# A change to a kernel

A Trainium2 kernel in Tile. Each change is traced through the code before it is run; then its result is given, and at the end why.

## The inputs

From the reference program:

~~~python
D_MODEL = 1024
BATCH = 1
SEQ = 128
DEPTH = 1
DEC_BATCH = 1
DEC_SEQ = 2048
PAST_LEN = 128
GRID_W = 64
N_MIXERS = 2
HGRN_EXPAND = 128
HGRN_HEADS = D_MODEL // HGRN_EXPAND
HGRN_DK = HGRN_EXPAND
HGRN_DV = D_MODEL // HGRN_HEADS
CHUNK = 32
N_HGRN = (DEPTH + N_MIXERS - 1) // N_MIXERS
N_CONV = DEPTH // N_MIXERS
CONV_W = 3
D_FF = 2816
N_MOD = 6
EPS = 1e-6
kernel_name = "hybrid_hgrn2_shortconv_dit_step"
_drawn_inputs = setup_inputs
def setup_inputs(seed: int = 0) -> dict:
    key = jax.random.key(seed)
    ks = jax.random.split(key, 22)
    hk = HGRN_HEADS * HGRN_DK
    hv = HGRN_HEADS * HGRN_DV
    def nrm(k, shape, scale):
        return jax.random.normal(k, shape, jnp.float32) * scale
    return {
        "x_prompt": nrm(ks[0], (BATCH, SEQ, D_MODEL), 1.0),
        "x_sample": nrm(ks[1], (DEC_BATCH, DEC_SEQ, D_MODEL), 1.0),
        "state_hgrn": nrm(ks[2], (DEC_BATCH, N_HGRN, 2, HGRN_HEADS, HGRN_DK, HGRN_DV), 0.5),
        "c": nrm(ks[3], (DEC_BATCH, D_MODEL), 1.0),
        "c_ctx": nrm(ks[4], (D_MODEL,), 1.0),
        "ada_w": nrm(ks[5], (DEPTH, D_MODEL, N_MOD * D_MODEL), 0.5 * D_MODEL ** -0.5),
        "ada_b": nrm(ks[6], (DEPTH, N_MOD * D_MODEL), 0.02),
        "norm_mix_w": 1.0 + nrm(ks[7], (DEPTH, D_MODEL), 0.05),
        "norm_ffn_w": 1.0 + nrm(ks[8], (DEPTH, D_MODEL), 0.05),
        "hgrn_w_in": nrm(ks[9], (N_HGRN, D_MODEL, 3 * hk + 2 * hv), D_MODEL ** -0.5),
        "hgrn_lower_bounds": nrm(ks[10], (2, N_HGRN + 1, hk), 0.1),
        "hgrn_gnorm_w": 1.0 + nrm(ks[11], (N_HGRN, HGRN_DV), 0.05),
        "hgrn_w_out": nrm(ks[12], (N_HGRN, hv, D_MODEL), hv ** -0.5),
        "sconv_w_in": nrm(ks[13], (N_CONV, D_MODEL, 3 * D_MODEL), D_MODEL ** -0.5),
        "sconv_conv_w": nrm(ks[14], (N_CONV, CONV_W, D_MODEL), CONV_W ** -0.5),
        "sconv_conv_b": nrm(ks[15], (N_CONV, D_MODEL), 0.01),
        "sconv_w_out": nrm(ks[16], (N_CONV, D_MODEL, D_MODEL), D_MODEL ** -0.5),
        "ffn_w_up": nrm(ks[17], (DEPTH, D_MODEL, 2 * D_FF), D_MODEL ** -0.5),
        "ffn_conv_w": nrm(ks[18], (DEPTH, CONV_W, D_FF), CONV_W ** -0.5),
        "ffn_conv_b": nrm(ks[19], (DEPTH, D_FF), 0.01),
        "ffn_w_down": nrm(ks[20], (DEPTH, D_FF, D_MODEL), D_FF ** -0.5),
        "final_norm_w": 1.0 + nrm(ks[21], (D_MODEL,), 0.05),
    }
def setup_inputs(seed=0):
    import zlib
    import numpy as np
    out = dict(_drawn_inputs(seed))
    spreads = {}
    factors = {'state_hgrn': 8.0, 'norm_ffn_w': 4.145, 'hgrn_gnorm_w': 5.545, 'ffn_conv_b': 26.512}
    for name, (base, spread) in spreads.items():
        noise = np.random.default_rng([zlib.crc32(name.encode()), seed]).standard_normal(out[name].shape)
        drawn = base * np.exp(spread * noise) if base else spread * noise
        out[name] = __import__('jax').numpy.asarray(drawn.astype(out[name].dtype))
    for name, factor in factors.items():
        out[name] = (out[name] * factor).astype(out[name].dtype)
    return out
~~~

## The kernel

This version passes the check below. Parts that the changes do not touch are left out, as marked.

~~~python
import bisect
import math
from contextlib import ExitStack
import concourse.bass as bass
import concourse.tile as tile
from concourse import mybir
from concourse.masks import make_identity
from concourse._compat import with_exitstack
F32 = mybir.dt.float32
F16 = mybir.dt.float16
U32 = mybir.dt.uint32
AF = mybir.ActivationFunctionType
ALU = mybir.AluOpType
PSUM = bass.MemoryType.PSUM
DRAM = bass.MemoryType.DRAM
P = 128
D = 1024
KT = D // P
HEADS = 8
NLAT = 2048
NCTX = 128
NTOK = NLAT + NCTX
NCB = 22
ROW = 64
EPS = 1e-6
WS = 64.0
IWS = 1.0 / WS
PIECES = [(0, 512), (512, 512), (1024, 512), (1536, 512), (2048, 128)]
CTX = 4
PV_ADAB = 0
PV_NM = 48
PV_NF = 56
PV_FW = 64
PV_LB = 72
PV_GN = 104
PV_CW = 105
PV_CB = 171
PV_C = 193
PV_N = 209
class Probe:
    def __init__(self, born, size):
        self.born = self.last = born
        self.size = size
    def __getitem__(self, _):
        return self
    def __getattr__(self, name):
        if name.startswith("__"):
            raise AttributeError(name)
        return lambda *a, **k: self
class Count:
    def __init__(self, clock):
        self.clock = clock
    def __getattr__(self, name):
        if name.startswith("__"):
            raise AttributeError(name)
        def op(*args, **kw):
            self.clock[0] += 1
            todo = [*args, *kw.values()]
            while todo:
                t = todo.pop()
                if isinstance(t, Probe):
                    t.last = self.clock[0]
                elif isinstance(t, (list, tuple)):
                    todo.extend(t)
        return op
class Counts:
    def __init__(self, clock):
        self.vector = self.scalar = self.tensor = self.gpsimd = self.sync = Count(clock)
CONST = {"I32", "I16", "ones", "mh", "pv", "gw64", "cws", "mod", "wmod", "g64"}
BASE = 16512
GRAIN = 512
TINY = 32
ARENA = 415 * 512
TINIES = 3 * 1024
NEVER = 1 << 60
AGE = 400
TRIES = 60
def nbytes(shape, dt):
    return math.prod(shape[1:]) * (2 if dt == F16 else 4)
def place(tiles, far):
    at = [0] * len(tiles)
    for grain, lo, hi, some in (
            (TINY, 0, TINIES, [i for i, t in enumerate(tiles) if t.size <= 256]),
            (GRAIN, TINIES, ARENA, [i for i, t in enumerate(tiles) if t.size > 256])):
        slots = (hi - lo) // grain
        size = lambda i: -(-tiles[i].size // grain)
        age = lambda i: tiles[i].last - tiles[i].born
        some.sort(key=lambda i: (age(i) < NEVER // 2, size(i) != 11, age(i) <= AGE,
                                 -min(size(i), 16), tiles[i].born))
        tries = 0
        while True:
            lives = [[] for _ in range(slots)]
            bad = None
            for i in some:
                t, n = tiles[i], size(i)
                packed = age(i) > AGE or n == 11
                room = []
                for lv in lives:
                    j = bisect.bisect(lv, (t.born, 0))
                    before = t.born - lv[j - 1][1] + 1 if j else NEVER
                    after = lv[j][0] - t.last + 1 if j < len(lv) else NEVER
                    room.append(min(before, after, far))
                best, where = 0, -1
                for st in (1 if n < 2 or n > 8 else 2 if n < 3 else 4, 1):
                    for s in range(0, slots - n + 1, st):
                        if room[s] > best:
                            g = min(room[s : s + n])
                            if g > best:
                                best, where = g, s
                                if packed or g == far:
                                    break
                    if where >= 0:
                        break
                if where < 0:
                    bad = i
                    break
                for lv in lives[where : where + n]:
                    bisect.insort(lv, (t.born, t.last))
                at[i] = lo + where * grain
            if bad is None:
                break
            tries += 1
            if tries > TRIES:
                return None
            some.remove(bad)
            some.insert(0, bad)
    return at
@with_exitstack
def backbone_kernel(ctx: ExitStack, tc: tile.TileContext, **io):
    nc = tc.nc
    ps = ctx.enter_context(tc.tile_pool(name="ps", bufs=4, space=PSUM))
    dr = ctx.enter_context(tc.tile_pool(name="dr", bufs=1, space=DRAM))
    clock = [0]
    tiles = []
    keep = []
    def probe(shape, dt, tag):
        tiles.append(Probe(clock[0], nbytes(shape, dt)))
        if tag in CONST:
            tiles[-1].born = 0
            keep.append(tiles[-1])
        return tiles[-1]
    def no_probe(shape, *_):
        return Probe(0, 0)
    stages(Counts(clock), probe, no_probe, no_probe, **io)
    for t in keep:
        t.last = NEVER
    at = next(a for a in (place(tiles, far) for far in (600, 300, 200, 100, 50, 20)) if a)
    arena = ctx.enter_context(nc.sbuf_tensor([P, ARENA // 4], F32))
    base = int(arena.addr) if hasattr(arena, "addr") else BASE
    uid = [0, 0]
    def tl(shape, dt, tag):
        uid[0] += 1
        assert nbytes(shape, dt) == tiles[uid[0] - 1].size
        return nc.alloc_sbuf_tensor_at(f"{tag}_{uid[0]}", shape, dt,
                                       offset=base + at[uid[0] - 1])[:]
    def pt(shape, tag, dt=F32):
        uid[1] += 1
        return ps.tile(shape, dt, tag=tag, name=f"{tag}_p{uid[1]}", bufs=4)
    def drt(shape, dt, tag):
        return dr.tile(shape, dt, tag=tag, name=tag)
    stages(nc, tl, pt, drt, **io)
def stages(nc, tl, pt, drt, xT, adaH, adaT, pvec, w_in, w_out, w_up, w_down, state, yT, st_out):
    V = nc.vector
    A = nc.scalar
    T = nc.tensor
    G = nc.gpsimd
    rt = tl
    def eight(group, shape, dt):
        return lambda k: tl(shape, dt, "x8")
    I32 = tl([P, P], F32, "I32")
    if not isinstance(I32, Probe):
        make_identity(nc, I32)
    I16 = tl([P, P], F16, "I16")
# ... lines 174 to 185 left out
        G.affine_select(out=mk[sl, 0], in_=mk[sl, 0], compare_op=ALU.is_ge, fill=0.0,
                        base=0, pattern=[[1, 64]], channel_multiplier=-1)
        G.affine_select(out=mk[sl, 1], in_=mk[sl, 1], compare_op=ALU.is_ge, fill=0.0,
                        base=0, pattern=[[-1, 64]], channel_multiplier=1)
# ... lines 190 to 199 left out
    for i in range(2):
        V.tensor_tensor(lbx[:, :, i], lbv[:, :, i], lbm, ALU.subtract)
    A.activation(lbx, lbx, AF.Exp)
    V.tensor_tensor(lbm, lbx[:, :, 0], lbx[:, :, 1], ALU.add)
    V.reciprocal(lbm, lbm)
    V.tensor_tensor(lbm, lbm, lbx[:, :, 0], ALU.mult)
    c0 = tl([P, 2, 8], F32, "c0")
    c1 = tl([P, 2, 8], F32, "c1")
    V.tensor_scalar(c0, lbm, 0.5, 0.5, ALU.mult, ALU.add)
    V.tensor_scalar(c1, lbm, -0.5, 0.5, ALU.mult, ALU.add)
    A.activation(cst, pv[:, PV_C : PV_C + 16].rearrange("p (s k) -> p s k", s=2), AF.Silu)
    gw64 = tl([P, 1], F32, "gw64")
    V.tensor_scalar_mul(gw64, pv[:, PV_GN : PV_GN + 1], WS)
    cws = tl([P, 66], F32, "cws")
    V.tensor_scalar_mul(cws, pv[:, PV_CW : PV_CW + 66], IWS)
    mod = tl([P, 48, 2], F32, "mod")
    def ada_add(j0, j1, acc):
        V.tensor_tensor(
            mod[:, j0:j1], acc,
            pv[:, PV_ADAB + j0 : PV_ADAB + j1].unsqueeze(2).to_broadcast([P, j1 - j0, 2]),
            ALU.add)
    def broadcast_c():
        out = []
        for i in range(2):
            t = rt([P, D], F32, "wp")
            for j in range(2):
                dg = rt([P, 4, P], F32, "sg")
                V.tensor_tensor(dg, I32.unsqueeze(1).to_broadcast([P, 4, P]),
                                cst[:, i, 4 * j : 4 * j + 4].unsqueeze(2)
                                .to_broadcast([P, 4, P]), ALU.mult)
                A.activation(t[:, j * 512 : (j + 1) * 512], spread(dg, 512, "sc"), AF.Copy)
            out.append(t)
        return out
    def ada_half(i, j0):
        pr = pt([2, 512], "pj")
        for k in range(KT):
            raw = rt([P, 512], F32, ("op", "qb", "kvb")[k % 3])
# ... lines 237 to 241 left out
        row = rt([2, 512], F32, "SB")
        A.activation(row, pr, AF.Copy)
        pc = pt([P, 4, 2], "sc")
        for k in range(4):
            T.transpose(pc[:, k], row[:, k * P : (k + 1) * P], I32[:2, :2])
        ada_add(j0, j0 + 4, pc)
        yield
    def ada_one(j, tag="wr"):
        raw = rt([P, D], F32, tag)
        i = j - 4 if j < 8 else j - 12
        nc.sync.dma_start(raw, adaT[i * P : (i + 1) * P, :])
        for s in range(2):
            junk = rt([P, D], F16, "og" if tag == "wr" else "SB")
            V.scalar_tensor_tensor(junk, raw, 1.0, cs[s], ALU.mult, ALU.mult,
                                   accum_out=mod[:, j, s : s + 1])
    wmod = tl([P, 2, 8, 2], F32, "wmod")
    def norm_scale(i, col, chunk, k0=0, k1=KT):
        V.scalar_tensor_tensor(
            wmod[:, i, k0:k1], mod[:, 8 * chunk + k0 : 8 * chunk + k1], 1.0,
            pv[:, col + k0 : col + k1].unsqueeze(2).to_broadcast([P, k1 - k0, 2]),
            ALU.add, ALU.mult)
    def rstd_diag(pss, n, tag):
        nb = n // P
        r = tl([P, 4], F32, "rs")
        V.tensor_scalar(r[:, :nb], pss[:, :nb], 1.0 / D, EPS, ALU.mult, ALU.add)
        r2 = tl([P, 4], F32, "rs2")
        G.tensor_tensor(r2[:, :nb], r[:, :nb], mh[:, :nb], ALU.pow)
        dg = rt([P, 4, P], F32, tag)
        V.tensor_tensor(dg[:, :nb], I32.unsqueeze(1).to_broadcast([P, nb, P]),
                        r2[:, :nb].unsqueeze(2).to_broadcast([P, nb, P]), ALU.mult)
        return dg
    def spread(dg, n, bank):
        bc = pt([P, 512], bank)
        for j in range(n // P):
            T.matmul(bc[:, j * P : (j + 1) * P], ones, dg[:, j], start=True, stop=True)
        return bc
    def norm(xs, n, tags, dtag, eng, finish, bank="sc"):
        acc = rt([P, 512], F32, tags[2])
        A.activation(acc[:, :n], xs[0][:, :n], AF.Square)
        for k in range(1, KT):
            sq = rt([P, 512], F32, tags[k % 2])
            A.activation(sq[:, :n], xs[k][:, :n], AF.Square)
            eng.tensor_tensor(acc[:, :n], acc[:, :n], sq[:, :n], ALU.add)
        yield
        pss = pt([P, 4], bank)
        for j in range(n // P):
            T.matmul(pss[:, j : j + 1], acc[:, j * P : (j + 1) * P], ones[:, 0:1],
                     start=True, stop=True)
        dg = rstd_diag(pss, n, dtag)
        yield
        finish(spread(dg, n, bank))
    norms = []
    def begin(g):
        next(g)
        norms.append(g)
    def tick():
        for g in list(norms):
            if next(g, 0) == 0:
                norms.remove(g)
    def modulated(xs, bc, n, i, chunk, s, alloc, ttag, ks=range(KT), pool=()):
        hs = []
        for k in ks:
            t = rt([P, 512], F32, ttag[k % len(ttag)])
            V.scalar_tensor_tensor(t[:, :n], xs[k][:, :n], wmod[:, i, k, s : s + 1],
                                   bc[:, :n], ALU.mult, ALU.mult)
# ... lines 307 to 309 left out
            if k in pool:
                A.activation(t[:, :n], t[:, :n], AF.Identity, bias=sh)
                G.tensor_tensor(h[:, 1, :], t[:, :n], h[:, 0, :], ALU.subtract)
            else:
                V.scalar_tensor_tensor(h[:, 1, :], t[:, :n], sh, h[:, 0, :],
                                       ALU.add, ALU.subtract)
            hs.append(h)
        return hs
    def load_w(src, dsthi, dstlo, scale=WS):
        raw = rt([P, D], F32, "wr")
        nc.sync.dma_start(raw, src)
        r3 = raw.rearrange("p (k c) -> p k c", c=P)
        if isinstance(scale, float):
            A.activation(dsthi, r3, AF.Copy, scale=scale)
        else:
            A.activation(dsthi, r3, AF.Identity, scale=scale)
        V.scalar_tensor_tensor(dstlo, r3, scale, dsthi, ALU.mult, ALU.subtract)
    def mm3(out, whl, hhl, n, first, last):
        T.matmul(out, whl[0], hhl[:, 0, :n], start=first, stop=False)
        T.matmul(out, whl[0], hhl[:, 1, :n], start=False, stop=False)
        T.matmul(out, whl[1], hhl[:, 0, :n], start=False, stop=last)
    H = {}
    XS = {}
    def load_x(p):
        t0, n = PIECES[p]
        XS[p] = []
        if p == CTX:
            xc = rt([P, KT, n], F32, "wr")
            get = lambda k: xc[:, k]
        else:
            get = eight(("even", "odd", "lv", "lv")[p], [P, 512], F32)
        for k in range(KT):
            x = get(k)
            nc.sync.dma_start(x[:, :n], xT[k * P : (k + 1) * P, t0 : t0 + n])
            XS[p].append(x)
    POOL = [(), (), (2, 4, 6), (2, 4, 6), (2, 4, 6)]
    def norm1_out(p, bc, ks=range(KT)):
        n = PIECES[p][1]
        def alloc(k):
            if n == 512:
                return tl([P, 2, 512], F16, "H")
            return tl([P, 2, n], F16, "Hc")
        H.setdefault(p, []).extend(
            modulated(XS[p], bc, n, 0, 0, int(p == CTX), alloc,
                      ["SB", "oT", "SB", "og"] if POOL[p] else ["SB"], ks,
                      pool=POOL[p]))
    def norm1(p, eng):
        begin(norm(XS[p], PIECES[p][1], SQ3, "o16", eng, lambda bc: norm1_out(p, bc)))
    SQ = ["o16", "oT", "og", "SB"]
    SQ3 = ["o16", "oT", "og"]
    def blk(t):
        return t.rearrange("p (b h c) -> p b h c", h=2, c=32)
    def half(t):
        return t.rearrange("p (b h c) -> p b h c", h=2, c=64)
    def qtr(t):
        return t.rearrange("p (b h g c) -> p b h g c", h=2, g=2, c=32)
    PC = {}
    spill = {}
    WT = {}
    def head_qf(hd, i):
        w = rt([P, 2, KT, P], F16, "wp")
        load_w(w_in[hd, i], w[:, 0], w[:, 1])
        WT.setdefault(hd, ([], []))[0].append(w)
    def head_vg(hd):
        wvg = WT[hd][1]
        wvg.extend(rt([P, KT, 2 * P], F16, "wp") for _ in range(2))
        for i in range(2):
            load_w(w_in[hd, 3 + i], wvg[0][:, :, i * P : (i + 1) * P],
                   wvg[1][:, :, i * P : (i + 1) * P])
    def head_weights(hd):
        for i in range(3):
            head_qf(hd, i)
        head_vg(hd)
    def qf_mm(hd, p, i, pj, ks):
        n = PIECES[p][1]
        w = WT[hd][0][i]
        for k in ks:
            mm3(pj[:, :n], (w[:, 0, k], w[:, 1, k]), H[p][k], n, k == 0, k == KT - 1)
    def qf_out(hd, p, i, pj):
        n = PIECES[p][1]
        small = n != 512
# ... lines 391 to 400 left out
        A.activation(ft, ft, AF.Identity, bias=c0[:, d, hd : hd + 1],
                     scale=c1[:, d, hd : hd + 1])
    def project_qf(hd, p, i):
        pj = pt([P, 512], "pj")
        qf_mm(hd, p, i, pj, range(KT))
        qf_out(hd, p, i, pj)
# ... lines 407 to 457 left out
    def unit1a(hd, p, u):
# ... lines 459 to 467 left out
        W = rt([P, 2, 256], F32, "W")
# ... lines 469 to 489 left out
            def bc32(t, g):
                return t[:, :nb, :, g].to_broadcast([P, nb, 2, 32])
# ... lines 492 to 546 left out
    def unit2(hd, p, u):
# ... lines 548 to 571 left out
        SF = un["SF"] = st["SF"]
# ... lines 573 to 625 left out
    def turn(hd, p):
        nb = PIECES[p][1] // P
        n = nb * P
        o16 = PC[hd, p]["o16"]
        pT = pt([P, 2, 512], "sc", F16)
        for i in range(2):
            for j in range(nb):
                c = slice(j * P, (j + 1) * P)
                T.transpose(pT[:, i, c], o16[:, i, c], I16)
        oT = rt([P, 2, 512], F16, "oT")
        A.activation(oT[:, :, :n], pT[:, :, :n], AF.Copy)
        sp = drt([P, 2, n], F16, f"sp{hd}_{p}")
        nc.sync.dma_start(sp, oT[:, :, :n])
        spill[hd, p] = sp
    def back(hd, p):
        st = PC[hd, p]
        if p == CTX - 1:
            SB = rt([P, 4, P], F32, "SB")
# ... lines 644 to 649 left out
        for j in range(3, -1, -1):
            dst = SB[:, j - 1] if j > 0 else (SBn[:, 3] if p > 0 else None)
            if dst is not None:
                V.scalar_tensor_tensor(dst, SB[:, j], D128[:, j], kvb[:, j * P : (j + 1) * P],
                                       ALU.mult, ALU.add)
    def back_out(hd, p):
        st = PC[hd, p]
        op, qb, SB = st["op"], st["qb"], st["SB"]
        po = pt([P, 512], "sc")
        for j in range(3, -1, -1):
            c = slice(j * P, (j + 1) * P)
            T.matmul(po[:, c], qb[:, c], SB[:, j], start=True, stop=True)
        V.tensor_tensor(op, po, op, ALU.add)
        norm_gate(hd, p)
    def scan_steps(hd):
# ... lines 665 to 691 left out
    NSEG = 8
    before, mid, after = {}, {}, {}
    for hd in range(HEADS):
        for i, lists in enumerate(scan_steps(hd)):
            for todo, items in zip((before, mid, after), lists):
                todo.setdefault(hd * NSEG + i, []).extend(items)
    def run(items):
        for f, *args in items:
            f(*args)
    a0, a1, a2 = (ada_half(i, j0) for i, j0 in enumerate((8, 0, 12)))
    bcs = []
    next(a0), next(a0)
    load_x(0)
    g0 = norm(XS[0], 512, SQ3, "o16", V, bcs.append)
    cs = broadcast_c()
    next(a0)
    norm_scale(0, PV_NM, 1, 0, 4)
    next(g0)
    next(a1)
    next(g0)
    next(a1)
    next(g0, 0)
    next(a1)
    for i in range(3):
        head_qf(0, i)
    norm1_out(0, bcs[0], range(4))
    pj0 = [pt([P, 512], "pj") for _ in range(3)]
    for k in range(4):
        for i in range(3):
            qf_mm(0, 0, i, pj0[i], (k,))
        if k == 1:
            for j in range(4, 8):
                ada_one(j, "wp")
            ada_add(4, 8, mod[:, 4:8])
            next(a2), next(a2), next(a2)
            norm_scale(0, PV_NM, 1, 4, 8)
    norm1_out(0, bcs[0], range(4, KT))
# ... lines 729 to 739 left out
    for hd in range(HEADS):
        for p in range(CTX):
            for part in range(2):
                i = hd * NSEG + 2 * p + part
                run(before[i])
                if i < 2:
                    tick()
                else:
                    project_qf(hd, p, 2 * part)
                    tick()
                run(mid.get(i, []))
                if part == 1:
                    project_vg(hd, p)
                elif i > 0:
                    project_qf(hd, p, 1)
                if (p, part) == (3, 1):
                    for i3 in range(3):
                        project_qf(hd, CTX, i3)
# ... lines 758 to 761 left out
                if i in (1, 3, 5):
                    if i == 3:
                        load_x(3)
                    norm1((i + 3) // 2, V)
                if hd > 0 and nada[0] < 48:
                    ada_one(nada[0])
                    nada[0] += 1
    ada_add(16, 48, mod[:, 16:48])
    norm_scale(1, PV_NF, 4)
    g64 = tl([P, 2, 8, 2], F32, "g64")
    for i, chunk in enumerate((2, 5)):
        V.tensor_scalar_mul(g64[:, i], mod[:, 8 * chunk : 8 * chunk + 8], IWS)
    Z7 = ("B11", "B21", "B22", "T1", "T2", "T3", "T4")
    HN = 256
    X = {}
    TT = {}
    OG = {}
    xsp = {}
    def load_res(p):
        t0, n = PIECES[p]
        X[p] = tl([P, KT, n], F32, "X")
        for m in range(KT):
            nc.sync.dma_start(X[p][:, m], xT[m * P : (m + 1) * P, t0 : t0 + n])
    def load_og(p, heads):
        n = PIECES[p][1]
        for k in heads:
            t = tl([P, 2, n], F16, "og2")
            nc.sync.dma_start(t, spill[k, p])
            OG[p, k] = t
    wo = []
    def load_wo(m):
        w = tl([P, 2, KT, P], F16, "wo")
        load_w(w_out[m], w[:, 0], w[:, 1], gw64)
        wo.append(w)
    def project(p, heads, ms=range(KT)):
        n = PIECES[p][1]
        s = int(p == CTX)
        for m in ms:
            pj = pt([P, 512], "pj")
            for k in heads:
                mm3(pj[:, :n], (wo[m][:, 0, k], wo[m][:, 1, k]), OG[p, k], n,
                    k == heads[0], k == heads[-1])
            x = X[p][:, m]
            V.scalar_tensor_tensor(x, pj[:, :n], g64[:, 0, m, s : s + 1], x, ALU.mult, ALU.add)
    def keep(p):
        n = PIECES[p][1]
        xsp[p] = drt([P, KT, n], F32, f"xsp{p}")
        for i in range(0, KT, 2):
            nc.sync.dma_start(xsp[p][:, i : i + 2], X[p][:, i : i + 2])
    def split(dst, src, scale=None):
        A.activation(dst[0], src, AF.Copy)
        V.tensor_tensor(dst[1], src, dst[0], ALU.subtract)
    def operands(p, x):
        TT[p] = {}
        def half2(z, src):
            t = TT[p][z] = tl([P, 2, 4, HN], F16, "T")
            split((t[:, 0], t[:, 1]), src)
        b11, b12, b21, b22 = (x[:, 4 * k : 4 * k + 4, HN * j : HN * j + HN]
                              for k in range(2) for j in range(2))
        half2("B11", b11)
# ... lines 822 to 824 left out
        eng = G if p > 1 else V
        eng.tensor_tensor(b11, b12, b11, ALU.subtract)
        eng.tensor_tensor(b12, b22, b12, ALU.subtract)
        eng.tensor_tensor(b22, b22, b11, ALU.subtract)
        eng.tensor_tensor(b21, b21, b22, ALU.subtract)
        yield
        half2("T1", b11)
# ... lines 832 to 836 left out
        half2("T4", b21)
    def norm2(p):
        x = X[p]
        n = PIECES[p][1]
        s = int(p == CTX)
        keep(p)
        def finish(bc):
            for k in range(KT):
                V.scalar_tensor_tensor(x[:, k], x[:, k], wmod[:, 1, k, s : s + 1], bc[:, :n],
                                       ALU.mult, ALU.mult)
                A.activation(x[:, k], x[:, k], AF.Identity, bias=mod[:, 24 + k, s : s + 1])
                if k == 3:
                    yield
            yield
            if p == CTX:
                TT[p] = tl([P, 2, KT, n], F16, "T")
                split((TT[p][:, 0], TT[p][:, 1]), x)
            else:
                yield from operands(p, x)
        def steps():
            bc = []
            yield from norm([x[:, k] for k in range(KT)], n, ["s", "s", "s"], "s", V, bc.append)
            yield from finish(bc[0])
        begin(steps())
    USP = {}
    def quad(cb, i):
        w = {}
        WQ[cb, i] = w
        def part(z, src):
            t = w[z] = tl([P, 2, 512], F16, "w7")
            A.activation(t[:, 0], src, AF.Copy, scale=WS)
            V.scalar_tensor_tensor(t[:, 1], src, WS, t[:, 0], ALU.mult, ALU.subtract)
        raw = []
        for j in range(2):
            raw.append(tl([P, D], F32, "r"))
            nc.sync.dma_start(raw[j], w_up[cb + j, i])
        yield
        a11, a12, a21, a22 = (raw[j][:, 512 * k : 512 * k + 512]
                              for j in range(2) for k in range(2))
        s1, s2, s3, s4 = (tl([P, 512], F32, "s") for _ in range(4))
        G.tensor_tensor(s1, a21, a22, ALU.add)
        G.tensor_tensor(s2, s1, a11, ALU.subtract)
        G.tensor_tensor(s3, a11, a21, ALU.subtract)
        G.tensor_tensor(s4, a12, s2, ALU.subtract)
        yield
        for z, src in (("A11", a11), ("A12", a12), ("A22", a22), ("A21", a21), ("S1", s1),
                       ("S2", s2), ("S3", s3), ("S4", s4)):
            part(z, src)
            yield
    WQ = {}
    PROD = {1: ("A11", "B11", "A", True), 2: ("A12", "B21", "B", True),
            6: ("S2", "T2", "A", False), 5: ("S1", "T1", "C", True),
            7: ("S3", "T3", "A", False), 3: ("S4", "B22", "C", False),
            4: ("A22", "T4", "A", False)}
    def product(q, i, w, T7):
        za, zb, bank, first = PROD[i]
        if first:
            q[bank] = pt([P, 512], "pj" if bank == "A" else "sc")
        out = q[bank][:, :HN]
        wt, tt = w[za], T7[zb]
        for k in range(4):
            ks = slice(k * P, k * P + P)
            for n, (a, b) in enumerate(((0, 0), (0, 1), (1, 0))):
                T.matmul(out, wt[:, a, ks], tt[:, b, k], start=first and k == 0 and n == 0,
                         stop=i in (2, 3, 4) and k == 3 and n == 2, skip_group_check=True)
        sc = q["scale"]
        (c11, c12), (c21, c22) = ([m[:, HN * j : HN * j + HN] for j in range(2)] for m in q["out"])
        def add(dst, src):
            V.scalar_tensor_tensor(dst, src, sc, dst, ALU.mult, ALU.add)
        if i == 1:
            A.activation(c11, out, AF.Copy, scale=sc)
        elif i == 2:
            add(c11, out)
        elif i == 6:
            A.activation(c12, out, AF.Copy, scale=sc)
        elif i == 7:
            A.activation(c22, out, AF.Copy, scale=sc)
            add(c22, q["C"][:, :HN])
        elif i == 3:
            add(c12, out)
        elif i == 4:
            A.activation(c21, out, AF.Copy, scale=sc)
    def conv(cols, p, n):
        for cb, y, a in cols:
            A.activation(y, a, AF.Identity, bias=pv[:, PV_CB + cb : PV_CB + cb + 1],
                         scale=cws[:, 22 + cb : 23 + cb])
        yield
        row = ROW if p != CTX else n
        for cb, y, a in cols:
            y3 = y.rearrange("p (r c) -> p r c", c=row)
            a3 = a.rearrange("p (r c) -> p r c", c=row)
            V.scalar_tensor_tensor(y3[:, :, 1:], a3[:, :, : row - 1], cws[:, cb : cb + 1],
                                   y3[:, :, 1:], ALU.mult, ALU.add)
            V.scalar_tensor_tensor(y3[:, :, : row - 1], a3[:, :, 1:], cws[:, 44 + cb : 45 + cb],
                                   y3[:, :, : row - 1], ALU.mult, ALU.add)
        yield
    ZU = ("B11", "B21", "T1", "T3", "T2", "T4", "B22")
    UD = {p: drt([P, 7, 2, NCB // 2, HN], F16, f"ud{p}") for p in range(CTX)}
    UC = drt([P, NCB, 2, NCTX], F16, "uc")
    pending = []
    def post(n=1):
        for _ in range(n):
            for g in pending[:3]:
                if next(g, 0) == 0:
                    pending.remove(g)
    def gate(cb, p, qa, qg):
        y = tl([P, 2, 2, HN], F32, "y")
        flat = y.rearrange("p j h c -> p (j h c)")
        yield from conv([(cb + j, flat[:, 512 * j : 512 * j + 512], qa["out"][j])
                         for j in range(2)], p, 512)
        A.activation(flat, flat, AF.Silu)
        yield
        V.tensor_tensor(flat, flat, qg["tile"], ALU.mult)
        yield
        u = tl([P, 7, 2, HN], F16, "u")
        def part(z, src):
            split((u[:, z : z + 2, 0], u[:, z : z + 2, 1]), src)
        t13 = tl([P, 2, HN], F32, "t")
        G.tensor_tensor(t13[:, 0], y[:, 0, 1], y[:, 0, 0], ALU.subtract)
        G.tensor_tensor(t13[:, 1], y[:, 1, 1], y[:, 0, 1], ALU.subtract)
        t24 = tl([P, 2, HN], F32, "t")
        G.tensor_tensor(t24[:, 0], y[:, 1, 1], t13[:, 0], ALU.subtract)
        G.tensor_tensor(t24[:, 1], y[:, 1, 0], t24[:, 0], ALU.subtract)
        part(0, y[:, :, 0])
        yield
        split((u[:, 6, 0], u[:, 6, 1]), y[:, 1, 1])
        yield
        part(2, t13)
        yield
        yield
        part(4, t24)
        nc.sync.dma_start(UD[p][:, :, :, cb // 2], u)
    def up(cb, p):
        qa, qg = ({"scale": s, "tile": tl([P, 2 * 512], F32, "c7")} for s in (1.0, IWS))
        for q in (qa, qg):
            q["out"] = [q["tile"][:, 512 * j : 512 * j + 512] for j in range(2)]
        for i in (1, 2, 6, 5, 7, 3, 4):
            while any(PROD[i][0] not in WQ.get((cb, j), {}) for j in range(2)):
                post()
            product(qa, i, WQ[cb, 0], TT[p])
            product(qg, i, WQ[cb, 1], TT[p])
            post()
            tick()
        pending.append(gate(cb, p, qa, qg))
    def gate_ctx(cb, pa, pg):
        n = NCTX
        y = tl([P, n], F32, "y")
        g = tl([P, n], F32, "y")
        A.activation(g, pg, AF.Copy, scale=IWS)
        yield from conv([(cb, y, pa)], CTX, n)
        A.activation(y, y, AF.Silu)
        yield
        G.tensor_tensor(y, y, g, ALU.mult)
        u = tl([P, 2, n], F16, "u")
        yield
        split((u[:, 0], u[:, 1]), y)
        nc.sync.dma_start(UC[:, cb], u)
    def up_ctx(cb):
        n = NCTX
        for j in range(2):
            pa, pg = pt([P, 512], "pj"), pt([P, 512], "pj")
            for pp, i in ((pa, 0), (pg, 1)):
                for k in range(KT):
                    wt = WQ[cb, i][("A11", "A12", "A21", "A22")[2 * j + k // 4]]
                    ks = slice(k % 4 * P, k % 4 * P + P)
                    mm3(pp[:, :n], (wt[:, 0, ks], wt[:, 1, ks]), TT[CTX][:, :, k], n,
                        k == 0, k == KT - 1)
            pending.append(gate_ctx(cb + j, pa[:, :n], pg[:, :n]))
            post()
    KP = NCB // 2
    MP = KT // 2
    RD = {}
    DW = [{} for _ in range(MP)]
    XD = {}
    UT = {}
    def load_rd(i):
        RD[i] = {}
        for j in range(2):
            m = 2 * i + j
            src = (w_down[:, :, m * P : (m + 1) * P]
                   .rearrange("(k h) p c -> h p k c", h=2))
            for h in range(2):
                r = RD[i]["A%d%d" % (j + 1, h + 1)] = tl([P, KP, P], F32, "rawd")
                nc.sync.dma_start(r, src[h])
    def part(i, z, src):
        t = DW[i][z] = tl([P, 2, KP, P], F16, "wd")
        A.activation(t[:, 0], src, AF.Copy, scale=WS)
        V.scalar_tensor_tensor(t[:, 1], src, WS, t[:, 0], ALU.mult, ALU.subtract)
    def blocks_down(i):
        load_rd(i)
        for z in ("A11", "A12", "A21", "A22"):
            part(i, z, RD[i][z])
            yield
    def sums_down(i):
        a11, a12, a21, a22 = (RD[i][z] for z in ("A11", "A12", "A21", "A22"))
        V.tensor_tensor(a22, a21, a22, ALU.add)
        part(i, "S1", a22)
        yield
        V.tensor_tensor(a21, a11, a21, ALU.subtract)
        part(i, "S3", a21)
        yield
        V.tensor_tensor(a11, a22, a11, ALU.subtract)
        part(i, "S2", a11)
        yield
        V.tensor_tensor(a12, a12, a11, ALU.subtract)
        part(i, "S4", a12)
        yield
    def load_xd(p, j, h, n=HN):
        x = tl([P, MP, n], F32, "x")
        for i in range(MP):
            XD[p, 2 * i + j, h] = x[:, i]
            nc.sync.dma_start(x[:, i], xsp[p][:, 2 * i + j, h * HN : h * HN + n])
    def load_uc():
        UT[CTX] = []
        for k in range(2):
            t = tl([P, NCB // 2, 2, NCTX], F16, "U")
            nc.sync.dma_start(t, UC[:, KP * k : KP * k + KP])
            UT[CTX].extend(t[:, i] for i in range(KP))
    def down_ctx(i):
        n = NCTX
        for j in range(2):
            m = 2 * i + j
            pd = pt([P, 512], "pj")
            for cb in range(NCB):
                w = DW[i]["A%d%d" % (j + 1, cb % 2 + 1)]
                mm3(pd[:, :n], (w[:, 0, cb // 2], w[:, 1, cb // 2]), UT[CTX][cb], n,
                    cb == 0, cb == NCB - 1)
            x = XD[CTX, m, 0]
            V.scalar_tensor_tensor(x, pd[:, :n], g64[:, 1, m, 1:2], x, ALU.mult, ALU.add)
    def load_ut(p, z):
        UT[p, z] = []
        for b in range(2):
            t = tl([P, KP, HN], F16, "U")
            nc.sync.dma_start(t, UD[p][:, ZU.index(z), b])
            UT[p, z].append(t)
    BANK = {}
    def down(p, n):
        za, zb, bank, first = PROD[n]
        for i in range(MP):
            if first and i % 2 == 0:
                BANK[bank, i // 2] = pt([P, 2, HN], "sc" if bank == "B" else "pj")
            while za not in DW[i]:
                post()
            get = lambda b: BANK[b, i // 2][:, i % 2]
            out = get(bank)
            w = DW[i][za]
            for k in range(KP):
                for q, (a, b) in enumerate(((0, 0), (0, 1), (1, 0))):
                    T.matmul(out, w[:, a, k], UT[p, zb][b][:, k],
                             start=first and i % 2 == 0 and k == 0 and q == 0,
                             stop=n in (2, 3, 4) and k == KP - 1 and q == 2,
                             skip_group_check=True)
            for src, j, h in {1: (("A", 0, 0),), 2: (("B", 0, 0),), 6: (("A", 0, 1),),
                              5: (("C", 1, 1),), 7: (("A", 1, 1),), 3: (("C", 0, 1),),
                              4: (("A", 1, 0),)}[n]:
                m = 2 * i + j
                x = XD[p, m, h]
                V.scalar_tensor_tensor(x, get(src), g64[:, 1, m, 0:1], x, ALU.mult, ALU.add)
            post()
            tick()
    def final_norm(p, h, n, bank="sc"):
        xs = [XD[p, m, h] for m in range(KT)]
        def finish(bc):
            t0 = PIECES[p][0] + h * HN
            r = tl([P, n], F32, "n")
            A.activation(r, bc[:, :n], AF.Copy)
            for m in range(KT):
                x = xs[m]
                w = pv[:, PV_FW + m : PV_FW + m + 1]
                V.scalar_tensor_tensor(x, x, w, r, ALU.mult, ALU.mult)
                nc.sync.dma_start(yT[m * P : (m + 1) * P, t0 : t0 + n], x)
        begin(norm(xs, n, ["n", "n", "n"], "n", V, finish, bank))
    EARLY = list(range(HEADS - 1))
    LATE = [HEADS - 1]
    ALL = EARLY + LATE
# ... lines 1112 to 1119 left out
            run(before.get(step, []))
            project(p, EARLY, (2 * i,))
            run(mid.get(step, []))
            project(p, EARLY, (2 * i + 1,))
            run(after.get(step, []))
            step += 1
    run(mid.get(step, []))
    load_og(2, ALL)
    load_res(2)
    for m in range(KT):
        project(2, ALL, (m,))
        tick()
        if m == 0:
            for p in (0, 1):
                load_og(p, LATE)
                project(p, LATE)
        if m in (1, 4):
            norm2(m // 4)
        if m == 5:
            load_og(3, ALL)
            load_res(3)
            load_og(CTX, ALL)
            load_res(CTX)
    pending.extend([quad(0, 0), quad(0, 1)])
    for m in range(KT):
        project(3, ALL, (m,))
        project(CTX, ALL, (m,))
        tick()
        if m == 1:
            norm2(2)
        if m > 1:
            post(2)
    post(20)
    norm2(3)
    norm2(CTX)
    for cb in range(0, NCB, 2):
        last = cb + 2 == NCB
        for p in range(CTX):
            up(cb, p)
            if p == 1 and cb:
                up_ctx(cb)
            if not last and p in (1, 2):
                pending.append(quad(cb + 2, p - 1))
            if last and p < 2:
                pending.append(blocks_down(p))
            if last and p == 2:
                load_uc()
                for j in range(2):
                    load_xd(CTX, j, 0, NCTX)
        if cb == 0:
            up_ctx(cb)
    pending.extend([blocks_down(2), blocks_down(3)])
    for i in range(MP):
        pending.append(sums_down(i))
    for i in range(MP):
        while "A22" not in DW[i]:
            post()
        down_ctx(i)
        tick()
        post(2)
        if i == 3:
            load_ut(0, PROD[1][1])
            load_xd(0, 0, 0)
    final_norm(CTX, 0, NCTX)
    NEED = {1: (0, 0), 6: (0, 1), 5: (1, 1), 4: (1, 0)}
    todo = [(p, n) for p in range(CTX)
            for n in ((1, 2, 6, 5, 7, 3, 4), (1, 6, 5, 7, 3, 2, 4))[p == CTX - 1]]
    for k, (p, n) in enumerate(todo):
        if k + 1 < len(todo):
            p1, n1 = todo[k + 1]
            if k:
                load_ut(p1, PROD[n1][1])
        down(p, n)
        if k == 0:
            load_ut(p1, PROD[n1][1])
        if k + 1 < len(todo) and n1 in NEED:
            load_xd(p1, *NEED[n1])
        if n in (3, 4):
            final_norm(p, int(n == 3), HN)
    while norms:
        tick()
    while norms:
        tick()
def kernel(**inputs):
    import numpy as np
    import concourse.bacc as bacc
    from concourse.bass_utils import run_bass_kernel_spmd as run
    g = {k: np.asarray(v) for k, v in inputs.items()}
    f = np.ascontiguousarray
    def cols(a):
        return a.reshape(-1, P).T
# ... lines 1211 to 1231 left out
    args = {k: nc.dram_tensor(k, a.shape, mybir.dt.from_np(a.dtype), kind="ExternalInput").ap()
            for k, a in arrays.items()}
    for k, shape in outs.items():
        args[k] = nc.dram_tensor(k, shape, F32, kind="ExternalOutput").ap()
    with tile.TileContext(nc) as tc:
        backbone_kernel(tc, **args)
    r = run(nc, [arrays], core_ids=[0]).results[0]
# ... lines 1239 to 1241 left out
~~~

## The check

Each version is built for the chip and then run in the instruction-level simulator with its race detector on. The run must end, and the outputs must be finite and agree with the reference within bounds. A version can fail by a data race, a semaphore race, a deadlock, NaN or inf, wrong values, a read of memory that it has not written, or a refusal by the build. The simulator fills memory that was never written with NaN and refuses most reads of bytes that still belong to an earlier tile. Tile gives a tile its slot at its first write; tiles of one tag take their slots in the order in which the code first writes them, while other ready work may be reordered; a deadlock over slots is found when the kernel is built.

## Change 1, to the kernel above

~~~diff
--- before.py
+++ after.py
@@ -87,13 +87,14 @@
         age = lambda i: tiles[i].last - tiles[i].born
         some.sort(key=lambda i: (age(i) < NEVER // 2, size(i) != 11, age(i) <= AGE,
                                  -min(size(i), 16), tiles[i].born))
-        tries = 0
+        tight = []
         while True:
             lives = [[] for _ in range(slots)]
             bad = None
             for i in some:
                 t, n = tiles[i], size(i)
-                packed = age(i) > AGE or n == 11
+                packed = (age(i) > AGE or n == 11
+                          or any(t.born <= b and a <= t.last for a, b in tight))
                 room = []
                 for lv in lives:
                     j = bisect.bisect(lv, (t.born, 0))
@@ -119,9 +120,9 @@
                 at[i] = lo + where * grain
             if bad is None:
                 break
-            tries += 1
-            if tries > TRIES:
+            if len(tight) > TRIES:
                 return None
+            tight.append((tiles[bad].born, tiles[bad].last))
             some.remove(bad)
             some.insert(0, bad)
     return at
@@ -873,14 +874,16 @@
         yield
         a11, a12, a21, a22 = (raw[j][:, 512 * k : 512 * k + 512]
                               for j in range(2) for k in range(2))
-        s1, s2, s3, s4 = (tl([P, 512], F32, "s") for _ in range(4))
-        G.tensor_tensor(s1, a21, a22, ALU.add)
-        G.tensor_tensor(s2, s1, a11, ALU.subtract)
-        G.tensor_tensor(s3, a11, a21, ALU.subtract)
-        G.tensor_tensor(s4, a12, s2, ALU.subtract)
-        yield
-        for z, src in (("A11", a11), ("A12", a12), ("A22", a22), ("A21", a21), ("S1", s1),
-                       ("S2", s2), ("S3", s3), ("S4", s4)):
+        for z, src in (("A11", a11), ("A12", a12), ("A22", a22), ("A21", a21)):
+            part(z, src)
+            yield
+        G.tensor_tensor(a22, a21, a22, ALU.add)
+        G.tensor_tensor(a21, a11, a21, ALU.subtract)
+        G.tensor_tensor(a11, a22, a11, ALU.subtract)
+        G.tensor_tensor(a12, a12, a11, ALU.subtract)
+        yield
+        yield
+        for z, src in (("S1", a22), ("S3", a21), ("S2", a11), ("S4", a12)):
             part(z, src)
             yield
     WQ = {}
@@ -890,14 +893,15 @@
             4: ("A22", "T4", "A", False)}
     def product(q, i, w, T7):
         za, zb, bank, first = PROD[i]
-        if first:
-            q[bank] = pt([P, 512], "pj" if bank == "A" else "sc")
-        out = q[bank][:, :HN]
+        if first and q["i"] == 0:
+            q["banks"][bank] = pt([P, 2, HN], "sc" if bank == "B" else "pj")
+        q[bank] = q["banks"][bank][:, q["i"]]
+        out = q[bank]
         wt, tt = w[za], T7[zb]
         for k in range(4):
             ks = slice(k * P, k * P + P)
             for n, (a, b) in enumerate(((0, 0), (0, 1), (1, 0))):
-                T.matmul(out, wt[:, a, ks], tt[:, b, k], start=first and k == 0 and n == 0,
+                T.matmul(out, wt[:, a, ks], tt[:, b, k], start=first and q["i"] == 0 and k == 0 and n == 0,
                          stop=i in (2, 3, 4) and k == 3 and n == 2, skip_group_check=True)
         sc = q["scale"]
         (c11, c12), (c21, c22) = ([m[:, HN * j : HN * j + HN] for j in range(2)] for m in q["out"])
@@ -909,9 +913,10 @@
             add(c11, out)
         elif i == 6:
             A.activation(c12, out, AF.Copy, scale=sc)
+        elif i == 5:
+            A.activation(c22, out, AF.Copy, scale=sc)
         elif i == 7:
-            A.activation(c22, out, AF.Copy, scale=sc)
-            add(c22, q["C"][:, :HN])
+            add(c22, out)
         elif i == 3:
             add(c12, out)
         elif i == 4:
@@ -934,11 +939,12 @@
     UD = {p: drt([P, 7, 2, NCB // 2, HN], F16, f"ud{p}") for p in range(CTX)}
     UC = drt([P, NCB, 2, NCTX], F16, "uc")
     pending = []
+    gates = []
     def post(n=1):
         for _ in range(n):
-            for g in pending[:3]:
-                if next(g, 0) == 0:
-                    pending.remove(g)
+            for todo in (gates, pending):
+                while todo and next(todo[0], 0) == 0:
+                    todo.pop(0)
     def gate(cb, p, qa, qg):
         y = tl([P, 2, 2, HN], F32, "y")
         flat = y.rearrange("p j h c -> p (j h c)")
@@ -958,32 +964,34 @@
         G.tensor_tensor(t24[:, 0], y[:, 1, 1], t13[:, 0], ALU.subtract)
         G.tensor_tensor(t24[:, 1], y[:, 1, 0], t24[:, 0], ALU.subtract)
         part(0, y[:, :, 0])
-        yield
         split((u[:, 6, 0], u[:, 6, 1]), y[:, 1, 1])
         yield
         part(2, t13)
-        yield
         yield
         part(4, t24)
         nc.sync.dma_start(UD[p][:, :, :, cb // 2], u)
-    def up(cb, p):
-        qa, qg = ({"scale": s, "tile": tl([P, 2 * 512], F32, "c7")} for s in (1.0, IWS))
-        for q in (qa, qg):
-            q["out"] = [q["tile"][:, 512 * j : 512 * j + 512] for j in range(2)]
+    def up(cb, ps):
+        qs = []
+        for p in ps:
+            banks = {}
+            for i, s in enumerate((1.0, IWS)):
+                t = tl([P, 2 * 512], F32, "c7")
+                qs.append({"scale": s, "tile": t, "i": i, "p": p, "banks": banks,
+                           "out": [t[:, 512 * j : 512 * j + 512] for j in range(2)]})
         for i in (1, 2, 6, 5, 7, 3, 4):
             while any(PROD[i][0] not in WQ.get((cb, j), {}) for j in range(2)):
                 post()
-            product(qa, i, WQ[cb, 0], TT[p])
-            product(qg, i, WQ[cb, 1], TT[p])
-            post()
-            tick()
-        pending.append(gate(cb, p, qa, qg))
-    def gate_ctx(cb, pa, pg):
+            for q in qs:
+                product(q, i, WQ[cb, q["i"]], TT[q["p"]])
+                if q["i"]:
+                    post()
+                    tick()
+        for k, p in enumerate(ps):
+            gates.append(gate(cb, p, qs[2 * k], qs[2 * k + 1]))
+    def gate_ctx(cb, a, g):
         n = NCTX
         y = tl([P, n], F32, "y")
-        g = tl([P, n], F32, "y")
-        A.activation(g, pg, AF.Copy, scale=IWS)
-        yield from conv([(cb, y, pa)], CTX, n)
+        yield from conv([(cb, y, a)], CTX, n)
         A.activation(y, y, AF.Silu)
         yield
         G.tensor_tensor(y, y, g, ALU.mult)
@@ -1001,7 +1009,10 @@
                     ks = slice(k % 4 * P, k % 4 * P + P)
                     mm3(pp[:, :n], (wt[:, 0, ks], wt[:, 1, ks]), TT[CTX][:, :, k], n,
                         k == 0, k == KT - 1)
-            pending.append(gate_ctx(cb + j, pa[:, :n], pg[:, :n]))
+            a, g = tl([P, n], F32, "y"), tl([P, n], F32, "y")
+            A.activation(a, pa[:, :n], AF.Copy)
+            A.activation(g, pg[:, :n], AF.Copy, scale=IWS)
+            pending.append(gate_ctx(cb + j, a, g))
             post()
     KP = NCB // 2
     MP = KT // 2
@@ -1150,24 +1161,20 @@
         if m > 1:
             post(2)
     post(20)
+    norm2(CTX)
     norm2(3)
-    norm2(CTX)
     for cb in range(0, NCB, 2):
         last = cb + 2 == NCB
-        for p in range(CTX):
-            up(cb, p)
-            if p == 1 and cb:
-                up_ctx(cb)
-            if not last and p in (1, 2):
-                pending.append(quad(cb + 2, p - 1))
-            if last and p < 2:
-                pending.append(blocks_down(p))
-            if last and p == 2:
-                load_uc()
-                for j in range(2):
-                    load_xd(CTX, j, 0, NCTX)
-        if cb == 0:
-            up_ctx(cb)
+        up(cb, (0, 1))
+        up_ctx(cb)
+        if not last:
+            pending.extend([quad(cb + 2, 0), quad(cb + 2, 1)])
+        else:
+            pending.extend([blocks_down(0), blocks_down(1)])
+            load_uc()
+            for j in range(2):
+                load_xd(CTX, j, 0, NCTX)
+        up(cb, (2, 3))
     pending.extend([blocks_down(2), blocks_down(3)])
     for i in range(MP):
         pending.append(sums_down(i))
~~~

### Trace

1. The hunks in order.
 - `place`: `tries` becomes a list `tight` of (born, last) spans. It alters `packed` and touches arena offsets only.
 - `quad`: the four `"s"` tiles go. Sums are now made in place in the two `"r"` tiles, and parts come in the order A11, A12, A22, A21, S1, S3, S2, S4.
 - `product`: one `[P, 2, HN]` PSUM tile holds the halves of two products (tags pj, sc). `start` is set only for `q["i"] == 0`. c22 is now copied at product 5 and added to at 7.
 - `post`: a second list `gates`; only the head of each list is stepped, not `pending[:3]`.
 - `gate`: two yields fewer.
 - `up`: takes a pair of pieces, with four `c7` tiles and banks shared per piece.
 - `gate_ctx`/`up_ctx`: PSUM is copied to `y` tiles at once.
 - Main loop: `norm2(CTX)` before `norm2(3)`; `up(cb, (0, 1))`, `up_ctx(cb)`, then quads or the down weights with `load_uc()` and `load_xd`, then `up(cb, (2, 3))`.

2. `place`. Does the retry loop still end? `tight` grows by one per retry, and `if len(tight) > TRIES: return None` stops it. The callers try six values of `far`. Whether some value places every tile depends on lifetimes that come partly from omitted code, so no space total can be formed. This stays a small open risk.

3. `quad` in place. New a22 = a21 + a22 is S1. New a21 = a11 − a21 uses the old a11 and is S3. New a11 = a22 − a11 = S1 − a11 is S2. New a12 = a12 − S2 is S4. The pairing `("S1", a22), ("S3", a21), ("S2", a11), ("S4", a12)` matches the old formulas. The four raw parts are traced before the G writes, so Tile orders each write after those reads. Operands are SBUF, legal for GpSimd.

4. `product`, bits. Bank A of piece 0: product 1 with i=0 starts with `start=True`. On trn2 that clears the whole 2 KiB bank's bits, per the Trainium skill's PSUM page, "PSUM — Partial Sum Buffer". The tile is 2·256·4 = 2048 bytes, one bank. Product 1 with i=1 has no start, finds its columns' bits clear and overwrites. Products 6, 7, 4 accumulate on A. Bank C starts at 5 with i=0 and again covers i=1. Could a second start clear an open half? Each bank has only one starting product (1, 2 or 5), executed before its i=1 half, so no.

5. `product`, sums. c11 = A1 + B2; c12 = A6 + C3; c22 = C5, then + A7; c21 = A4. Before, c22 was A7 + C5, the same sum. Reads of an open bank by ACT or DVE beside matmuls on the other half: Tile serializes same-bank accesses of two engines.

6. PSUM slots. `up(cb, (0, 1))` holds A0, A1, C0, C1 on pj: four of `bufs=4`. B0, B1 are two of four on sc. Inside this loop `tick` asks only for sc tiles (`norm` with bank "sc"), whose readers follow without needing a pj slot. `up_ctx` then takes pj tiles after the last readers of A and C (products 4 and 3) are traced. No cycle is visible.

7. Operand readiness at first use. `TT[1]` starts at m==4 and gets 3 + 8 = 11 ticks before `up(0, (0, 1))`. `operands` first writes B11 at the fourth tick. `TT[CTX]` is complete after four ticks and `up` gives 14 before `up_ctx(0)`. `TT[3]` also gets 14 ticks before its use; `operands` is partly omitted, but few lines are missing. Its printed opening makes B11 at tick four.

8. Do `WQ` waits end? For cb=2, first trip, `while any(PROD[i][0] not in WQ.get((cb, j), {}) ...): post()` steps the pending head: context gates first, then quad 0, then quad 1. Each finishes, so the loop ends.

9. Step counting of `post`. `next` on a yield returns None, and `None == 0` is false, so one call advances `pending[0]` by one step; only an exhausted generator lets the next one step in the same call. Context gates therefore progress one at a time.

10. `gate_ctx` consumers. `conv` yields twice, then one yield follows Silu and one follows `u = tl([P, 2, n], F16, "u")`. `nc.sync.dma_start(UC[:, cb], u)` is thus issued at the fifth `next`. Who reads `UC`? `load_uc`, through `nc.sync.dma_start(t, UC[:, KP * k : KP * k + KP])`, with KP = 11: columns 0–10 and 11–21.

11. Middle trips, cb = 10: the gates for 10 and 11 remain queued after `up_ctx`, but 14 posts in `up(10, (2, 3))` drain them, and nothing reads `UC` yet. No harm there.

12. Last trip, cb = 20. Are both context gates finished before `load_uc()`? By the end of `up(20, (0, 1))` both quads have delivered every part, S4 included, for product 3, so at most an exhausted quad is left. In `up_ctx(20)`, j=0: `gate_ctx(20)` is appended and `post()` gives it step one. j=1: `gate_ctx(21)` is appended and `post()` gives `gate_ctx(20)` step two. Even if something else headed the list, two calls could not reach the fifth step. The next lines are `pending.extend([blocks_down(0), blocks_down(1)])` and `load_uc()`. No post stands between.

13. So the second load, `UC[:, 11:22]`, is traced before the DMAs that write `UC[:, 20]` and `UC[:, 21]`. Can Tile's dependencies repair this? They follow traced order: the load has no earlier writer for those columns, and the later writes become write-after-read and must wait for the load. The removed arrangement ran `up(cb, 2)`, seven `post()` calls over `pending[:3]`, between `up_ctx(20)` and `load_uc()`. The moved call loses that interval.

14. Consequence. `UC` is allocated once by `drt` and columns 20, 21 are written nowhere earlier, since each cb occurs once. They hold the never-written fill, NaN. `down_ctx` uses `UT[CTX][20]` and `[21]` in every output block, so all 128 context tokens would be poisoned if the run went on.

15. Remaining places. `load_xd(CTX, ...)` reads `xsp[CTX]`, written by `keep` at `norm2(CTX)`; that is long before. `UD` columns: `down` starts after `down_ctx`, and many posts drain `gates` first: `down_ctx` alone adds `post(2)` four times, after the 14 of `up(20, (2, 3))`, and the `while "A22" not in DW[i]` loops add more. The last two gates have six yields each and need about thirteen posts after that `up`. At cb = 20, eight blocks steps remain plus sums, so enough posts run before the late pieces' `load_ut`.

16. Weighing. The premature `UC` read is certain on every schedule, because it is fixed by trace order. Arena placement failure is only possible and no line shows it. The expected failure is a read of DRAM scratch that was never written, whose symptom downstream would be NaN in the context columns of `yT`.

Verdict before the run: it reads memory that it has not written, or goes out of bounds (chance of passing: 4 in 100).

### Result

The version produced NaN or inf.

~~~text
NonfiniteError: uc_15456 has 65536 nan elements, 18.181818181818183%
~~~

## Trying a fix

Steps 12 and 13 found it: `uc_15456` is the read of `UC[:, 11:22]`, and the message's 65536 elements are 2 × 128 × 2 × 128, columns 20 and 21, or 2/11 = 18.18%. The repair must trace `load_uc()` after both gates' DMAs.

~~~diff
--- before.py
+++ after.py
@@ -1172,8 +1172,8 @@
         else:
             pending.extend([blocks_down(0), blocks_down(1)])
-            load_uc()
             for j in range(2):
                 load_xd(CTX, j, 0, NCTX)
         up(cb, (2, 3))
+    load_uc()
     pending.extend([blocks_down(2), blocks_down(3)])
     for i in range(MP):
~~~

`up(20, (2, 3))` makes at least 14 posts. The two context gates take five steps each with at most one shared call, so even from their start they finish within ten, and `load_uc()` then follows both writes. The `U` tiles are born later and die where they did, which eases the arena, although the greedy placement may come out differently. `load_ut` comes after its `UD` writers too. The down products remain unproven by the failed run. Chance of passing: 87 in 100.

The patched version passed the check.

The run confirms that the move cures the fault; the patched version was not run on a chip. Both context gates finish at the seventh of the 14 posts. The move traces the whole context load after `up(20, (2, 3))`, also the part for `UC[:, 0:11]`, whose writers had already been traced at the old place. Posting until both gates end before the old place should serve too (not run). No hunk of the change was tested alone.

## Why change 1 failed

The deciding rule is that Tile takes its dependencies from the traced order: a load traced before the writes is not made to follow them. What protected the load before the change was the distance, in posts, between `up_ctx(20)` and `load_uc()`; no statement waited for the context gates.

On a chip the load would fetch whatever DRAM held, so context rows would be wrong (not run).

The trace in hindsight. The forecast named the right fault, though the run reported it as NaN in the loaded `UC` data and not as an unwritten read. Step 12 decided it, with the fifth-`next` count of step 10.

Step 8 is false in "context gates first" for cb=2. In `up(0, (2, 3))` the 14 posts finish both context gates at the seventh call and carry `quad(2, 0)` through S1, so a quad heads the list. Its conclusion that the loop ends still holds.

Recounted and sound: 3 + 8 = 11 ticks, 14 posts, six yields and thirteen posts for two gates (ten of them run before `down` starts, three inside `down(0, 1)`), eight blocks steps left.

Step 2's doubt is settled for the failing and the patched version, since placement succeeded in both. Steps 2 and 7 leaned on left-out lines. The patched version's pass showed no second fault.

To carry over. When generator-driven writers are queued differently, or a read of what they write is moved, count the `next` calls each writer gets before the read is traced. The count must reach the step that issues the write, on every trip that the read depends on.
